# A change to a kernel

A Trainium2 kernel in raw Bass. Each change is traced through the code before it is run; then its result is given, and at the end why.

## The inputs

From the reference program:

~~~python
D_MODEL = 1024
BATCH = 1
SEQ = 128
DEPTH = 2
DEC_BATCH = 1
DEC_SEQ = 512
PAST_LEN = 256
GRID_W = 64
EPS = 1e-6
ROPE_THETA = 10000.0
BLOCK = 128
N_BRANCH = 3
A_HEADS = 8
A_NOPE = 64
A_ROPE = 32
A_QK = A_NOPE + A_ROPE
A_V = 64
Q_LORA = 384
KV_LORA = 256
B_GROUPS = 8
B_WIDTH = 512
B_CHUNK = 128
C_HEADS = 8
C_KV_HEADS = 2
C_GROUP = C_HEADS // C_KV_HEADS
C_HEAD_DIM = 64
WINDOW = 128
P_HEADS = 8
N_KEYS = 128
N_EXPERTS = N_KEYS * N_KEYS
P_QDIM = 256
P_TOPK = 16
TOKEN_BLOCK = 128
IN_SIZES = (Q_LORA, KV_LORA, A_ROPE, 2 * B_WIDTH, C_HEADS * C_HEAD_DIM,
            C_KV_HEADS * C_HEAD_DIM, C_KV_HEADS * C_HEAD_DIM, N_BRANCH * D_MODEL)
IN_DIM = sum(IN_SIZES)
IN_OFFSETS = tuple(sum(IN_SIZES[:i + 1]) for i in range(len(IN_SIZES) - 1))
kernel_name = 'hybrid_diffusion_prefix_trunk_step'
~~~

The reference program's inputs, by name, type and shape:

~~~text
x_prompt: float32 [1, 128, 1024]
x_sample: float32 [1, 512, 1024]
c: float32 [1, 1024]
cache_mla_ckv: float32 [1, 2, 256, 256]
cache_mla_krope: float32 [1, 2, 256, 32]
cache_swa_k: float32 [1, 2, 256, 2, 64]
cache_swa_v: float32 [1, 2, 256, 2, 64]
c_ctx: float32 [1024]
w_mod: float32 [2, 1024, 6144]
b_mod: float32 [2, 6144]
g_attn_norm: float32 [2, 1024]
w_in: float32 [2, 1024, 5536]
g_q_lora: float32 [2, 384]
w_uq: float32 [2, 384, 768]
g_kv_lora: float32 [2, 256]
w_ukv: float32 [2, 256, 1024]
g_qk_a_q: float32 [2, 96]
g_qk_a_k: float32 [2, 96]
w_o_a: float32 [2, 512, 1024]
g_v_b: float32 [2, 512]
w_s_b: float32 [2, 8, 128, 128]
b_s_b: float32 [2, 8, 128]
w_o_b: float32 [2, 512, 1024]
g_qk_c_q: float32 [2, 64]
g_qk_c_k: float32 [2, 64]
sink_c: float32 [2, 8]
w_o_c: float32 [2, 512, 1024]
w_out: float32 [2, 1024, 1024]
g_ffn_norm: float32 [2, 1024]
w_pq: float32 [2, 1024, 2048]
peer_keys: float32 [2, 8, 2, 128, 128]
peer_u: float32 [2, 16384, 1024]
peer_v: float32 [2, 16384, 1024]
~~~

## The kernel

This version passes the check below. Parts that the changes do not touch are left out, as marked.

~~~python
from contextlib import ExitStack
import concourse.bass as bass
from concourse import mybir
ALU = mybir.AluOpType
ACT = mybir.ActivationFunctionType
AX = mybir.AxisListType
F32 = mybir.dt.float32
U32 = mybir.dt.uint32
P = 128
D = 1024
L = 2
NT = 5
NKT = NT + 2
DK = D // P
EPS = 1e-6
H = 8
NOPE, ROPE, AQK = 64, 32, 96
QL, KVL = 384, 256
CD, CKV = 64, 2
TOPK = 16
NEXP = 128 * 128
SLOTS = H * TOPK
NEG = -1e30
LOW = -3.0e38
GELU_A = 0.7978845608028654
GELU_B = 0.044715
# ... lines 27 to 31 left out
NG = _at
UNIT = 2048
# ... lines 34 to 46 left out
UNO = {}
# ... lines 48 to 52 left out
NU = 3
# ... lines 54 to 61 left out
def norm_and_inputs(l):
    s = [("rows1", l)] + [("sqr", l, "n1", t) for t in TILES]
    s += [("n1", l, 0)]
    for t in TILES:
        s += [("n1", l, t + 1)] if t + 1 < NT else []
        s += [("hT1", l, t)]
    s += [("ctx", l)]
    for t in TILES:
        s += [("kv", l, t), ("sqr", l, "ckvN", t)]
    for t in TILES:
        s += [("cq", l, t), ("ckvN", l, t)]
    s += [("outlat", l), ("ckvT", l, 0)]
    for t in TILES:
        s += [("sqr", l, "cqN", t)]
    for k in range(NKT):
        s += [("ukv", l, k, 0), ("sqr", l, "kaN", k), ("ukv", l, k, 1)]
        s += [("cqN", l, k)] if k < NT else []
        s += [("ckvT", l, k + 1)] if k + 1 < NT else [("cqT", l, k + 1 - NT)]
        s += [("kaN", l, k)]
        s += [("kaT", l, k - 1)] if k else []
        s += [("u", l, k)] if k < NT else [("uq", l, k - NT, 0), ("uq", l, k - NT, 1), ("sqr", l, "qaN", k - NT)] + ([("qaN", l, k - NT - 1)] if k > NT else [])
    s += [("kaT", l, NKT - 1)]
    for t in range(NKT - NT, NT):
        s += [("cqT", l, t + 1)] if t + 1 < NT else []
        s += [("uq", l, t, 0), ("uq", l, t, 1), ("sqr", l, "qaN", t), ("qaN", l, t - 1)]
    for t in TILES:
        s += [("v", l, t), ("sqr", l, "vN", t)] + ([("vN", l, t - 1)] if t else [("qaN", l, NT - 1)])
    for t in TILES:
        s += [("kc", l, t)] + ([("vN", l, NT - 1)] if t == 0 else []) + [("sqr", l, "kcN", t)]
    for t in TILES:
        s += [("vm", l, t)]
    for t in TILES:
        s += [("qc", l, t), ("kcN", l, t), ("sqr", l, "qcN", t)] + ([("qcN", l, t - 1)] if t else [])
        s += {2: [("kcT", l, 0), ("kcT", l, 1)], 3: [("kcT", l, 2)], 4: [("kcT", l, 3), ("kcT", l, 4), ("qcN", l, 4)]}.get(t, [])
    return s + [("outkv", l)]
def attention(l):
    units = [(t, m, h) for t in TILES for m in range(2) for h in range(H)]
    n = len(units)
    s = [("qT", l, 0, 0)]
    for u in range(n + 2):
        if u < n:
            s += [("s", l) + units[u]]
        if 1 <= u <= n:
            s += [("PT", l) + units[u - 1]]
        if u % H == 5 and u + 3 < n:
            s += [("qT", l) + units[u + 3][:2]]
        if u >= 2:
            t, m, h = units[u - 2]
            s += [("O", l, t, m, h)]
            if h == H - 1:
                s += [("om", l, t, m)]
# ... lines 113 to 120 stand in the diff
    for bc in range(6):
        for t in tiles:
            s += [("g", l, bc, t), ("p", l, bc, t)]
    s += [("mT", l, tiles[0])]
    for j, t in enumerate(tiles):
        s += ([("mT", l, tiles[j + 1])] if j + 1 < len(tiles) else []) + [("o", l, t, 0)]
    for j, t in enumerate(tiles):
        s += [("o", l, t, 1), ("n2", l, t)]
        s += [("hT2", l, tiles[j - 1])] if j else []
    return s + [("hT2", l, tiles[-1])]
def route(l, gid, early=None):
    s = []
# ... lines 133 to 144 stand in the diff
def mod_items(l):
    s = []
# ... lines 147 to 228 stand in the diff
NUMBER = {}
_seen = {}
for _it in ITEMS:
    _seen[_it[0]] = _seen.get(_it[0], 0) + 1
    NUMBER[_it] = _seen[_it[0]]
ONE = ("mod", "kv", "cq", "ukv", "u", "uq", "v", "vm", "qc", "kc", "g", "p", "o", "ckvT", "cqT", "kcT", "sc", "pq", "sw")
PAIR = ("hT1", "hT2", "kaT", "mT", "qT", "s", "PT", "oT")
BANK, BEFORE, ACC_BEFORE = {}, {}, {}
_held = [()] * 8
_used = [-1] * 8
_open = False
def _take(it, bank, n):
    BANK[it] = 512 * bank
# ... lines 242 to 251 stand in the diff
        _open = False
        for _b in range(4):
            _held[_b] = (("ea",) + _it[1:], ("ex",) + _it[1:])
# ... lines 255 to 257 left out
    elif _k in PAIR:
        _take(_it, min((4, 6) if _open else (2, 4, 6), key=lambda b: max(_used[b:b + 2])), 2)
    elif _k in ONE:
        _take(_it, min(range(4, 8) if _open else range(2), key=lambda b: _used[b]), 1)
HEADS = [it for it in ITEMS if it[0] == "s"]
WIDTH = {"n1": (1, D), "ckvN": (1, KVL), "cqN": (1, QL), "kaN": (H, AQK), "qaN": (H, AQK), "vN": (1, 512), "kcN": (CKV, CD), "qcN": (H, CD)}
# ... lines 264 to 266 left out
for _it in ITEMS:
# ... lines 268 to 273 left out
MERGED_BEFORE = {}
_at = {}
for _it in ITEMS:
# ... lines 277 to 280 left out
def blocks_of(item):
# ... lines 282 to 299 left out
    if k == "pq":
        return [(l, item[2], ("pq", item[3] // 2, 0))]
    return []
LOADS = []
# ... lines 304 to 309 stand in the diff
            LOADS.append(_b)
        FINAL_ITEM[_b] = _it
NEXT_LOADS, SPACE, TURN = {}, [], []
_lying = [None] * NU
_turns = [0] * NU
for _n, _b in enumerate(LOADS):
    _r = min(range(NU), key=lambda r: -1 if _lying[r] is None else PLACE[FINAL_ITEM[_lying[r]]])
    if _lying[_r] is not None:
        NEXT_LOADS.setdefault(FINAL_ITEM[_lying[_r]], []).append(_n)
    _lying[_r] = _b
    _turns[_r] += 1
# ... lines 321 to 330 stand in the diff
    SAME[_n], _k = _at.get(_b, (None, 0))
    _at[_b] = (_n, _k + 1)
    TURN_OF[_n] = _k + 1
FIRST_IN = {(l, b): min(n for n in range(NSLOT) if BUF[n] == b and ETILES[n // SLOTS][0] == l) for l in range(L) for b in range(NBUF)}
# ... lines 335 to 343 stand in the diff
        semaphore = lambda n: ctx.enter_context(nc.semaphore(n))
        x = sb("x", [P, NT, D])
# ... lines 346 to 354 stand in the diff
        ss = sb("ss", [P, NSTAT])
        rstd = sb("rstd", [P, NSTAT])
        mhalf = sb("mhalf", [P, 1])
# ... lines 358 to 363 left out
        W0, HT0, R0 = NT * 1792, NT * 1792 + NU * UNIT, NT * 1792 + NU * UNIT + NT * D
        arena = sb("arena", [P, R0 + 22928])
        ar = lambda a, n: arena[:, a:a + n]
        at = lambda a, n: ar(R0 + a, n)
        zt = lambda t: ar(1792 * t, 1792)
        wring = [ar(W0 + r * UNIT, UNIT) for r in range(NU)]
        hT = lambda t: ar(HT0 + D * t, D).rearrange("p (k n) -> p k n", k=DK)
# ... lines 371 to 393 left out
        oT = lambda t: zt(t)[:, 0:1536].rearrange("p (k n) -> p k n", k=12)
# ... lines 395 to 399 left out
        scb = lambda q: at(18176 + QL * (q % 2), QL)
        cand = at(18944, 512)
        g2 = at(19456, D)
        cross = at(20480, D)
        diag = [at(21504 + P * r, P) for r in range(4)]
        index = [at(22016 + P * r, P).bitcast(U32) for r in range(2)]
        gate = [at(22272 + P * r, P) for r in range(2)]
# ... lines 407 to 413 stand in the diff
            _e[0] += n
            return arena[:, _e[0] - n:_e[0]]
        i16f = take(64)
        cv = take(32)
        ci = take(32).bitcast(U32)
        cab = take(64).bitcast(U32)
# ... lines 420 to 426 stand in the diff
        fps = ps[:, :, :].rearrange("p a n -> p (a n)")
        def psum(item):
            a = BANK[item]
            return fps[:, a:a + (D if item[0] in PAIR else 512)]
        modd = [nc.dram_tensor(f"mod_rows{l}", [2, 6144], F32, kind="Internal").ap() for l in range(L)]
        full_sem = {k: semaphore(f"full_{k}") for k in ONE + PAIR + ("O",)}
        ready_sem = {k: semaphore(f"ready_{k}") for k in ONE + PAIR + (
            "consts", "ex", "ew", "n1", "ckvN", "cqN", "kaN", "qaN", "vN", "kcN", "qcN", "om", "n2", "tk1", "tk2", "tkx", "tkg", "ea")}
        full = lambda *item: (full_sem[item[0]], NUMBER[item])
        ready = lambda *item: (ready_sem[item[0]], NUMBER[item])
        x_in, const_in, consts_in, cond_in = semaphore("x_in"), semaphore("const_in"), semaphore("consts_in"), semaphore("cond_in")
        cond_sig, cond_ready, const_ready = semaphore("cond_sig"), semaphore("cond_ready"), semaphore("const_ready")
        w_land = [semaphore(f"w_land{b}") for b in range(NU)]
        bmod_in, mod_stored = semaphore("bmod_in"), [semaphore(f"mod_stored{b}") for b in range(2)]
        rows1_in, rows2_in, g2_in = semaphore("rows1_in"), semaphore("rows2_in"), semaphore("g2_in")
        ctx_in, keys_in = semaphore("ctx_in"), semaphore("keys_in")
        sums_ready, mean_ready, root_ready = semaphore("sums_ready"), semaphore("mean_ready"), semaphore("root_ready")
        latents_stored, kv_stored, y_stored = semaphore("latents_stored"), semaphore("kv_stored"), semaphore("y_stored")
        max_ready = semaphore("max_ready")
# ... lines 446 to 452 stand in the diff
        def h2_of_slot(n):
            return h2(ETILES[n // SLOTS][1])
        block = ctx.enter_context(nc.Block())
        @block.sync
        def _(sp):
            def load(n):
                l, _, name = LOADS[n]
                _, at, size = UNO[name]
                src = ins["weights"][l:l + 1, at:at + P * size].rearrange("a (p n) -> (a p) n", p=P)
                sp.dma_start(wring[SPACE[n]][:, 0:size], src).then_inc(w_land[SPACE[n]], 16)
            row = lambda name, l: ins[name][l:l + 1]
            to_all = lambda r: r.partition_broadcast(P).rearrange("p a n -> p (a n)")
            for item in ITEMS:
                kind = item[0]
                l = item[1] if len(item) > 1 else None
                if kind == "start":
                    sp.dma_start(cond[:], ins["cond"]).then_inc(cond_in, 16)
# ... lines 470 to 486 stand in the diff
                    n = l * 6 + c
                    if n >= 2:
                        sp.wait_ge(mod_stored[n % 2], 16 * (n // 2))
                    if l and c < 2:
                        sp.wait_ge(dot_done, 2 * SLOTS)
                    src = row("b_mod", l)[:, c * D:(c + 1) * D].partition_broadcast(2).rearrange("p a n -> p (a n)")
                    sp.dma_start(modrow(c), src).then_inc(bmod_in, 16)
                elif kind == "modst":
                    c = item[2]
                    sp.wait_ge(*ready("mod", l, 2 * c + 1))
                    sp.dma_start(modd[l][:, c * D:(c + 1) * D], modrow(c)).then_inc(mod_stored[c % 2], 16)
                elif kind == "rows1":
                    for e in range(2):
                        sp.wait_ge(mod_stored[e], 16 * (3 * l + 1))
                    if l:
                        sp.wait_ge(*ready("n2", 0, NT - 1))
                        sp.wait_ge(*full("sc", 0, LAST_GROUP, 15))
# ... lines 504 to 544 left out
            sp.wait_ge(y_stored, 16 * NT)
            sp.wait_ge(latents_stored, 32 * L)
            sp.wait_ge(kv_stored, 32 * L)
        @block.gpsimd
        def _(pool):
# ... lines 550 to 552 left out
            for item in ITEMS:
                if item[0] == "sqr":
                    number, a = STAT[item[1:]]
                    cols, width = WIDTH[item[2]]
                    pool.wait_ge(sums_ready, number)
                    nc.gpsimd.tensor_scalar(ss[:, a:a + cols], ss[:, a:a + cols], 1.0 / width, EPS, ALU.mult, ALU.add).then_inc(mean_ready, 1)
                    pool.wait_ge(mean_ready, number)
                    nc.gpsimd.tensor_tensor(rstd[:, a:a + cols], ss[:, a:a + cols], mhalf[:].to_broadcast([P, cols]), ALU.pow).then_inc(root_ready, 1)
                elif item[0] == "qT" and item[2:] == (0, 0):
                    l = item[1]
# ... lines 563 to 574 stand in the diff
                            in_offset=bass.IndirectOffsetOnAxis(ap=index[n // SLOTS % 2][:, slot:slot + 1], axis=0)
                        ).then_inc(row_land[BUF[n]], 16)
        @block.tensor
        def _(pe):
            MM = nc.tensor.matmul
            TR = nc.tensor.transpose
            landed = set()
            def weight(b):
                if b not in landed:
                    landed.add(b)
# ... lines 585 to 604 stand in the diff
                        w = weight(blocks[k // 4]).rearrange("p (k n) -> p k n", k=4)
                        last = MM(dst[0:2, :], cond[:, k, :], w[:, k % 4, :], start=k == 0, stop=k == DK - 1)
                    done(last)
# ... lines 608 to 614 stand in the diff
                    done(last)
                elif kind == "hT2":
                    t = item[2]
                    pe.wait_ge(*ready("n2", l, t))
# ... lines 619 to 621 left out
                elif kind in ("kv", "cq", "u", "v", "qc", "kc"):
                    t = item[2]
# ... lines 624 to 630 stand in the diff
                    for k in range(2):
                        last = TR(dst[:, k * P:(k + 1) * P], z0(t)[:, k * P:(k + 1) * P], ident[:])
# ... lines 633 to 677 left out
                elif kind == "qT":
# ... lines 679 to 682 left out
                    else:
                        pe.wait_ge(*ready("qcN", l, t))
# ... lines 685 to 688 left out
                elif kind == "s":
                    t, m, h = item[2:]
                    ks = unit_tiles(t, m)
                    w, g = (AQK, h) if m == 0 else (CD, h // (H // CKV))
                    run = kaT if m == 0 else kcT
# ... lines 694 to 699 stand in the diff
                            pe.wait_ge(*ready("consts", l))
                        elif (t, m) == (0, 1):
                            pe.wait_ge(*ready("kcT", l, NT - 1))
# ... lines 703 to 724 left out
                elif kind == "O":
# ... lines 726 to 729 left out
                    dst = psum(("O", l, t, m, 0))
# ... lines 731 to 734 left out
                elif kind == "oT":
                    t, j = item[2:]
                    pe.wait_ge(*ready("om", l, t, j))
                    if j == 0:
                        pe.wait_ge(ob_ready, NUMBER[("vm", l, t)])
                        pieces = [otok[:, k * P:(k + 1) * P] for k in range(4)] + [zt(t)[:, k * P:(k + 1) * P] for k in range(4)]
                    else:
                        pieces = [otok[:, 512 + k * P:512 + (k + 1) * P] for k in range(4)]
                    for k, src in enumerate(pieces):
                        last = TR(dst[:, k * P:(k + 1) * P], src, ident[:])
# ... lines 745 to 757 stand in the diff
                    t = item[2]
                    pe.wait_ge(merge_ready, NUMBER[("p", l, 5, t)])
                    for k in range(DK):
                        last = TR(dst[:, k * P:(k + 1) * P], merged(t)[:, k * P:(k + 1) * P], ident[:])
                    done(last)
# ... lines 763 to 769 stand in the diff
                elif kind == "pq":
                    gid, q = item[2:]
                    ts = GROUPS[gid]
                    n = len(ts)
                    if q == 0:
# ... lines 775 to 781 stand in the diff
                    gid, q = item[2:]
                    if q == 0 and gid == 0:
                        pe.wait_ge(keys_in, 16 * (l + 1))
                    pe.wait_ge(*ready("pq", l, gid, q))
                    for j in range(len(GROUPS[gid])):
# ... lines 787 to 810 stand in the diff
                    for h in range(2):
                        lo, to = 64 * h, 64 * (1 - h)
# ... lines 813 to 815 left out
        def _(act):
            A = nc.scalar.activation
            act.wait_ge(cond_in, 16)
            A(csig[:], cond[:].rearrange("p k s -> p (k s)"), ACT.Tanh, scale=0.5).then_inc(cond_sig, 1)
            for item in ITEMS:
# ... lines 821 to 903 left out
                elif kind == "pq":
                    gid, q = item[2:]
                    n = len(GROUPS[gid]) * P
                    out(A(pqb(q)[:, 0:n], src[:, 0:n], ACT.Copy))
                elif kind == "sc":
# ... lines 909 to 920 stand in the diff
                    e = l * NT + t
                    act.wait_ge(slot_used, SLOTS * (e + 1))
                    if e:
# ... lines 924 to 945 stand in the diff
            TT, TS, STT = V.tensor_tensor, V.tensor_scalar, V.scalar_tensor_tensor
            V.memset(iota[:], 0.0)
# ... lines 948 to 955 left out
            TS(cflat, csig[:], 0.5, None, ALU.mult).then_inc(cond_ready, 1)
# ... lines 957 to 993 left out
            def top16(vals, inds, src, tmp):
                V.max(vals[:, 0:8], src)
                dve.drain()
                V.max_index(inds[:, 0:8], vals[:, 0:8], src)
                V.match_replace(tmp, vals[:, 0:8], src, LOW)
                dve.drain()
                V.max(vals[:, 8:16], tmp)
                dve.drain()
                V.max_index(inds[:, 8:16], vals[:, 8:16], tmp)
            heads_of = lambda a, h: a.rearrange("p (h n) -> p h n", h=h)
            wide = [P, 2, 16, 16]
            c4 = cand.rearrange("p (h a b) -> p h a b", h=2, a=16)
            cv3 = cv.rearrange("p (h k) -> p h k", h=2)
            for item in ITEMS:
                kind = item[0]
# ... lines 1009 to 1017 stand in the diff
                    done(last)
                    dve.drain()
                elif kind == "mod":
# ... lines 1021 to 1025 left out
                    row = modrow(c)[:, b % 2 * 512:(b % 2 + 1) * 512]
# ... lines 1027 to 1179 left out
                elif kind == "n2":
# ... lines 1181 to 1185 left out
                    STT(h2(t), x[:, t, :], r1[:], rows2[min(t, 1)][1], ALU.mult, ALU.mult)
                    dve.drain()
# ... lines 1188 to 1254 stand in the diff
                    dve.wait_ge(slot_used, SLOTS * (e + 1))
                    if t < 2:
                        dve.wait_ge(g2_in, 16 * (2 * l + t + 1))
# ... lines 1258 to 1262 left out
                elif kind == "ew":
                    t = item[2]
                    for c in range(2):
                        half = slice(c * 512, (c + 1) * 512)
                        dve.wait_ge(*full("sw", l, t, c))
                        TT(sq[:, half], psum(("sw", l, t, c)), g2[:, half], ALU.mult).then_inc(ready_sem["sw"], 1)
# ... lines 1269 to 1275 left out
        kind, b, k = name
        blocks = lambda w: w.reshape(-1, P, w.shape[1]).transpose(1, 0, 2)
        w_in = a["w_in"][l]
        first = {"cq": (0, 384), "kv": (384, 672), "u": (672, 1184), "v": (1184, 1696), "qc": (1696, 2208), "kc": (2208, 2464)}
        if kind in first:
# ... lines 1281 to 1304 left out
        for name, (_, at, size) in UNO.items():
# ... lines 1306 to 1324 left out
    mask = np.stack([np.where(k >= q, 0.0, NEG), np.where(k <= q, 0.0, NEG)], axis=1).astype(np.float32)
    pos = np.arange(4 * P)
    row, col = (pos // 64).astype(np.float32), (pos % 64).astype(np.float32)
# ... lines 1328 to 1333 left out
    rope = np.concatenate(parts, axis=1).astype(np.float32).reshape(4, P, 96).transpose(1, 0, 2)
# ... lines 1335 to 1339 left out
def kernel(**inputs):
# ... lines 1341 to 1344 left out
    ins = {n: nc.dram_tensor(f"in_{n}", v.shape, mybir.dt.from_np(v.dtype), kind="ExternalInput").ap() for n, v in arrays.items()}
    outs = {n: nc.dram_tensor(f"out_{n}", s, F32, kind="ExternalOutput").ap() for n, s in _OUTS.items()}
# ... lines 1347 to 1349 left out
~~~

## The check

Each version is built for the chip and then run in the instruction-level simulator with its race detector on. The run must end, and the outputs must be finite and agree with the reference within bounds. A version can fail by a data race, a semaphore race, a deadlock, NaN or inf, wrong values, a read of memory that it has not written, or a refusal by the build. The simulator fills memory that was never written with NaN and refuses most reads of bytes that still belong to an earlier tile.

## Change 1, to the kernel above

~~~diff
--- before.py
+++ after.py
@@ -113,8 +113,9 @@
             if m == 0 and h == 1 and t:
                 s += [("oT", l, t - 1, 0), ("oT", l, t - 1, 1)]
     return s + [("oT", l, NT - 1, 0), ("oT", l, NT - 1, 1), ("rows2", l), ("keys", l), ("g2", l, 0)]
-def turn(l, t, u):
-    return [("tk2", l, t, u), ("tkx", l, t, u), ("tkg", l, t, u)]
+def turn(l, t, u, alone):
+    s = [("tk2", l, t, u, j) for j in range(6)]
+    return s + ([("tkx", l, t, u), ("tkg", l, t, u)] if alone else [])
 def merge(l, gid):
     tiles = GROUPS[gid]
     s = []
@@ -133,12 +134,12 @@
     for q in range(17):
         s += [("pq", l, gid, q)] if q < 16 else []
         if q:
-            s += [("sc", l, gid, q - 1), ("tk1", l, gid, q - 1)]
+            s += [("sc", l, gid, q - 1)] + [("tk1", l, gid, q - 1, j) for j in range(len(GROUPS[gid]))]
         if q and q % 4 == 0 and early is not None:
-            s += turn(l, early, q // 4 - 1)
+            s += turn(l, early, q // 4 - 1, True)
     return s
 def choose(l, t):
-    return [i for u in range(4) for i in turn(l, t, u)]
+    return [i for u in range(4) for i in turn(l, t, u, False)] + [("tkx", l, t, 0), ("tkg", l, t, 0)]
 GROUPS = {0: (0, 1), 1: (2, 3, 4)}
 LAST_GROUP = max(GROUPS)
 GROUP_OF = {t: g for g, ts in GROUPS.items() for t in ts}
@@ -147,82 +148,67 @@
     for c in range(6):
         s += [("bmod", l, c), ("mod", l, 2 * c), ("mod", l, 2 * c + 1), ("modst", l, c)]
     return s
-GRP = 2
-NGRP = SLOTS // GRP
 ETILES = [(l, t) for l in range(L) for t in range(NT)]
-def tensor_cost(item):
+def pieces(items):
+    s = []
+    for i in items:
+        n = {"g": 4, "o": 4, "p": 2, "pq": 4}.get(i[0], 1)
+        s += [("part", i, j, n) for j in range(n - 1)] + [i]
+    return s
+def cost(item):
     k = item[0]
-    n = len(GROUPS[item[2]]) if k in ("pq", "sc", "tk1") else 1
-    return {"mod": 7.0, "hT2": 1.2, "g": 7.0, "p": 3.5, "mT": 1.2, "o": 7.0, "pq": 2.0 * n, "sc": .25 * n,
-            "n2": 3.0, "tk2": 9.0, "tk1": 1.0 * n}.get(k, 0.0)
-class Spread:
+    if k == "part":
+        k, n = item[1][0], len(GROUPS[item[1][2]]) if item[1][0] == "pq" else 1
+    else:
+        n = len(GROUPS[item[2]]) if k in ("pq", "sc") else 1
+    return {"mod": 7.0, "hT2": 1.2, "g": 1.76, "p": 1.76, "mT": 1.2, "o": 1.76, "pq": .5 * n, "sc": .25 * n,
+            "n2": 3.0, "tk2": 1.5, "tk1": 1.0}.get(k, 0.1)
+class Line:
     def __init__(self):
-        self.items = []
-        self.dotted = self.weighted = self.added = 0
-        self.later = []
-    def weigh(self):
-        self.items.append(("Ewt", self.weighted))
-        self.weighted += 1
-    def add(self):
-        self.items.append(("Emm", self.added))
-        self.added += 1
-        if self.added % NGRP == 0:
-            l, t = ETILES[self.added // NGRP - 1]
-            self.items += [("ea", l, t), ("ex", l, t)]
-            after = [("ew", l, t)]
-            if t == 0:
-                after.append(("g2", l, 1))
-            if l == L - 1:
-                after.append(("y", t))
-            self.later = [[("sw", l, t, 0), ("sw", l, t, 1)] + after]
-    def group(self):
-        if self.later:
-            self.items += self.later.pop(0)
-        self.items.append(("E", self.dotted))
-        self.dotted += 1
-        if self.dotted - self.weighted > 1:
-            self.weigh()
-        if self.weighted - self.added > 1:
-            self.add()
-    def flush(self):
-        while self.weighted < self.dotted:
-            self.weigh()
-        while self.added < self.weighted:
-            self.add()
-        while self.later:
-            self.items += self.later.pop(0)
-    def stretch(self, front, groups):
-        total = sum(tensor_cost(i) for i in front)
-        at = put = 0
-        for i in front:
-            while put < groups and at * groups >= (put + 0.5) * total:
-                self.group()
-                put += 1
-            self.items.append(i)
-            at += tensor_cost(i)
-        while put < groups:
-            self.group()
-            put += 1
-SEAM = 6
+        self.points = []
+    def put(self, at, items):
+        self.points += [(at, i) for i in items]
+    def spread(self, a, b, items):
+        total = sum(cost(i) for i in items)
+        at = 0.0
+        for i in items:
+            at += cost(i)
+            self.points.append((a + (b - a) * at / total, i))
+    def slots(self, l):
+        n = l * NT * SLOTS
+        for s in range(NT * SLOTS):
+            self.put(s, [("E", n + s)])
+            self.put(s + .4, [("Ea", n + s)])
+            self.put(s + LAG, [("Emm", n + s)])
+        for t in range(NT):
+            end = (t + 1) * SLOTS - 1 + LAG
+            self.put(end + .1, [("ea", l, t), ("ex", l, t)])
+            after = [("sw", l, t, 0), ("sw", l, t, 1), ("ew", l, t)] + ([("g2", l, 1)] if t == 0 else []) + ([("y", t)] if l == L - 1 else [])
+            self.put(end + 2.1, after)
+    def items(self):
+        return [i for _, i in sorted(self.points, key=lambda p: p[0])]
+LAG = 1.6
 def schedule():
-    s = Spread()
-    s.items += [("start",), ("consts", 0)] + mod_items(0)
+    s = [("start",), ("consts", 0)] + mod_items(0)
     for l in range(L):
-        s.items += norm_and_inputs(l) + attention(l) + merge(l, 0)
+        s += norm_and_inputs(l) + attention(l) + merge(l, 0)
         r = route(l, 0, 0)
         at = r.index(("pq", l, 0, 6))
-        s.items += r[:at]
-        s.stretch(r[at:], 6)
-        s.stretch(choose(l, 1) + merge(l, 1) + route(l, 1), 2 * NGRP - SEAM - 12 - 6)
-        s.stretch(choose(l, 2), 12)
-        s.stretch([], SEAM + 2)
-        s.stretch(choose(l, 3), 16)
-        beneath = [("consts", 1)] + mod_items(1) if l == 0 else []
-        s.stretch(beneath, NGRP - 16)
-        s.stretch(choose(l, 4), 16)
-        s.stretch([], 2 * NGRP - 18)
-        s.flush()
-    return s.items
+        s += r[:at]
+        line = Line()
+        line.slots(l)
+        line.spread(-2, 16, pieces(r[at:]))
+        line.spread(20, 110, choose(l, 1))
+        line.spread(16, 232, pieces(merge(l, 1) + route(l, 1)))
+        line.spread(232, 250, choose(l, 2))
+        line.spread(262, 330, choose(l, 3))
+        if l == 0:
+            line.spread(300, 560, mod_items(1))
+        line.spread(390, 460, choose(l, 4))
+        s += line.items()
+        if l == 0:
+            s += [("consts", 1)]
+    return s
 ITEMS = schedule()
 PLACE = {it: i for i, it in enumerate(ITEMS)}
 assert len(PLACE) == len(ITEMS)
@@ -242,10 +228,14 @@
     BEFORE[it] = sorted({h for b in range(bank, bank + n) for h in _held[b]})
     for b in range(bank, bank + n):
         _held[b] = (("om",) + it[1:4] if it[0] == "O" else it,)
-        _used[b] = PLACE[it]
+        _used[b] = max(PLACE[it], PLACE.get(("part", it, 0, 2), 0), PLACE.get(("part", it, 0, 4), 0))
 for _it in ITEMS:
     _k = _it[0]
-    if _k == "Emm" and _it[1] % (NT * NGRP) == 0:
+    if _k == "part" and _it[2] == 0:
+        _it, _k = _it[1], _it[1][0]
+    elif _it in BANK or _k == "part":
+        continue
+    if _k == "Emm" and _it[1] % (NT * SLOTS) == 0:
         _open = True
         ACC_BEFORE[_it[1]] = sorted({h for b in range(4) for h in _held[b]})
     elif _k == "ew" and _it[2] == NT - 1:
@@ -304,6 +294,8 @@
 LOAD_NO = {}
 FINAL_ITEM = {}
 for _it in ITEMS:
+    if _it[0] == "part":
+        _it = _it[1]
     for _b in blocks_of(_it):
         if _b not in LOAD_NO:
             LOAD_NO[_b] = len(LOADS)
@@ -321,10 +313,13 @@
     SPACE.append(_r)
     TURN.append(_turns[_r])
 NSLOT = len(ETILES) * SLOTS
-NBUF = 8
+NBUF = 9
 BUF = []
-for _l, _t in ETILES:
-    BUF += [(s % 4 if _t == 0 and s < 16 else (s + 4) % 5 if _t == 0 else (s + 2) % 5 if _t == 1 else s % NBUF) for s in range(SLOTS)]
+for _l in range(L):
+    BUF += [s % 5 for s in range(20)]
+    BUF += [s % 6 for s in range(236)]
+    BUF += [(s + 2) % 6 for s in range(4)]
+    BUF += [(s + 6) % 9 for s in range(380)]
 SAME, TURN_OF = {}, {}
 _at = {}
 for _n, _b in enumerate(BUF):
@@ -335,9 +330,11 @@
 FINAL_IN = {(l, b): max(n for n in range(NSLOT) if BUF[n] == b and ETILES[n // SLOTS][0] == l) for l in range(L) for b in range(NBUF)}
 for _e, (_l, _t) in enumerate(ETILES):
     if _e >= 2:
-        assert PLACE[("tk2", _l, _t, 0)] > PLACE[("Emm", NGRP * (_e - 1) - 1)]
-    for _u in range(4):
-        assert PLACE[("tkg", _l, _t, _u)] < PLACE[("E", NGRP * _e + 16 * _u)]
+        assert PLACE[("tk2", _l, _t, 0, 0)] > PLACE[("Emm", SLOTS * (_e - 1) - 1)]
+    assert PLACE[("tkg", _l, _t, 0)] < PLACE[("E", SLOTS * _e)]
+    if _t == 0:
+        for _u in range(4):
+            assert PLACE[("tkg", _l, _t, _u)] < PLACE[("E", SLOTS * _e + 32 * _u)]
 def build(nc, ins, outs):
     with ExitStack() as ctx:
         sb = lambda n, s, d=F32: ctx.enter_context(nc.sbuf_tensor(n, s, d))
@@ -346,9 +343,10 @@
         sq = sb("sq", [P, D])
         ident = sb("ident", [P, P])
         ones = sb("ones", [1, P])
-        mask = sb("mask", [P, 2, P])
-        rope = sb("rope", [P, 4, 96])
-        gains = sb("gains", [P, NG])
+        front = sb("front", [P, NG + 2 * P + 4 * 96])
+        gains = front[:, 0:NG]
+        mask = front[:, NG:NG + 2 * P].rearrange("p (s n) -> p s n", s=2)
+        rope = front[:, NG + 2 * P:NG + 2 * P + 4 * 96].rearrange("p (t n) -> p t n", t=4)
         bs = sb("bs", [P, H])
         cond = sb("cond", [P, DK, 2])
         csig = sb("csig", [P, DK * 2])
@@ -407,7 +405,7 @@
         h2 = lambda t: zt(t)[:, 0:D]
         top_v = lambda t: zt(t)[:, 1024:1280]
         top_i = lambda t: zt(t)[:, 1280:1536].bitcast(U32)
-        ring = [at(2048 * r, 2048) for r in range(4)] + [ar(HT0, 2048), ar(HT0 + 2048, 2048), at(8192, 2048), at(10240, 2048)]
+        ring = [at(2048 * r, 2048) for r in range(4)] + [front[:, 0:2048], ar(HT0, 2048), ar(HT0 + 2048, 2048), at(8192, 2048), at(10240, 2048)]
         tmpk = [sq[:, 256 * r:256 * (r + 1)] for r in range(2)]
         _e = [R0 + 22528]
         def take(n):
@@ -420,7 +418,7 @@
         cabf = take(64)
         sel = take(64)
         esum = take(8)
-        dots, dsq, dlin, dth, dgate, wts = (take(8) for _ in range(6))
+        dots, gel, wts = (take(16) for _ in range(3))
         assert _e[0] <= R0 + 22928
         ps = ctx.enter_context(nc.psum_tensor("ps", [P, 8, 512], F32))
         acc = [ps[:, 2 * h:2 * h + 2, :].rearrange("p a n -> p (a n)") for h in range(2)]
@@ -446,7 +444,7 @@
         ob_ready = semaphore("ob_ready")
         merge_ready = semaphore("merge_ready")
         row_land = [semaphore(f"row_land{b}") for b in range(NBUF)]
-        dot_done, tanh_done, wts_done = semaphore("dot_done"), semaphore("tanh_done"), semaphore("wts_done")
+        dot_done, masks_in = semaphore("dot_done"), semaphore("masks_in")
         diag_done, slot_used, acc_free = semaphore("diag_done"), semaphore("slot_used"), semaphore("acc_free")
         def block_in(b):
             return wring[SPACE[LOAD_NO[b]]][:, 0:UNO[b[2]][2]]
@@ -470,17 +468,17 @@
                     for n in range(NU):
                         load(n)
                     sp.dma_start(ident[:], ins["ident"]).then_inc(const_in, 16)
-                    sp.dma_start(mask[:], ins["mask"]).then_inc(const_in, 16)
-                    sp.dma_start(rope[:], ins["rope"]).then_inc(const_in, 16)
+                    sp.dma_start(mask, ins["mask"]).then_inc(masks_in, 16)
+                    sp.dma_start(rope, ins["rope"]).then_inc(masks_in, 16)
                     for t in range(NT):
                         src = ins["x_prompt"][0] if t == 0 else ins["x_sample"][0, (t - 1) * P:t * P, :]
                         sp.dma_start(x[:, t, :], src).then_inc(x_in, 16)
                 elif kind == "consts":
                     if l:
-                        sp.wait_ge(*ready("oT", 0, NT - 1, 1))
-                        sp.wait_ge(*ready("qcN", 0, NT - 1))
-                        sp.wait_ge(ob_ready, NT)
-                    sp.dma_start(gains[:], to_all(row("gains", l))).then_inc(consts_in, 16)
+                        sp.wait_ge(slot_used, FINAL_IN[0, 4] + 1)
+                        sp.dma_start(mask, ins["mask"]).then_inc(masks_in, 16)
+                        sp.dma_start(rope, ins["rope"]).then_inc(masks_in, 16)
+                    sp.dma_start(gains, to_all(row("gains", l))).then_inc(consts_in, 16)
                     sp.dma_start(bs[:], row("b_s", l).rearrange("a p n -> (a p) n")).then_inc(consts_in, 16)
                 elif kind == "bmod":
                     c = item[2]
@@ -563,12 +561,14 @@
                     for n in range(l * NT * SLOTS, (l + 1) * NT * SLOTS):
                         t, slot = n // SLOTS % NT, n % SLOTS
                         if slot % 32 == 0:
-                            pool.wait_ge(*ready("tk2", l, t, slot // 32))
+                            pool.wait_ge(*ready("tk2", l, t, slot // 32, 5))
+                        if n == FIRST_IN[l, BUF[n]] and BUF[n] == 4:
+                            pool.wait_ge(*ready("oT", l, NT - 1, 1))
                         if SAME[n] is not None:
                             pool.wait_ge(slot_used, SAME[n] + 1)
-                        if n == FIRST_IN[l, BUF[n]] and BUF[n] == 4:
+                        if n == FIRST_IN[l, BUF[n]] and BUF[n] == 5:
                             pool.wait_ge(*full("pq", l, GROUP_OF[1], 15))
-                        if n == FIRST_IN[l, BUF[n]] and BUF[n] in (5, 6, 7):
+                        if n == FIRST_IN[l, BUF[n]] and BUF[n] in (6, 7, 8):
                             pool.wait_ge(*full("pq", l, LAST_GROUP, 15))
                         pool.indirect_dma_start(
                             out=ring[BUF[n]], out_offset=None, in_=ins["experts"],
@@ -585,20 +585,27 @@
                     n = LOAD_NO[b]
                     pe.wait_ge(w_land[SPACE[n]], 16 * TURN[n])
                 return block_in(b)
-            def project(dst, lhs, blocks, cols):
-                for k in range(DK):
+            def project(dst, lhs, blocks, cols, steps):
+                for k in steps:
                     w = weight(blocks[k // 4]).rearrange("p (k n) -> p k n", k=4)
                     last = MM(dst[:, 0:cols], lhs[:, k, :], w[:, k % 4, :], start=k == 0, stop=k == DK - 1)
                 return last
             pe.wait_ge(cond_ready, 1)
             for item in ITEMS:
+                if item[0] == "part":
+                    _, item, piece, count = item
+                else:
+                    count = {"g": 4, "o": 4, "p": 2, "pq": 4}.get(item[0], 1) if (("part", item, 0, 2) in PLACE or ("part", item, 0, 4) in PLACE) else 1
+                    piece = count - 1
                 kind = item[0]
                 l = item[1] if len(item) > 1 else None
                 if item in BANK:
-                    for before in BEFORE[item]:
-                        pe.wait_ge(*ready(*before))
+                    if piece == 0:
+                        for before in BEFORE[item]:
+                            pe.wait_ge(*ready(*before))
                     dst = psum(item)
-                done = lambda op: op.then_inc(full_sem[kind], 1)
+                done = lambda op: op.then_inc(full_sem[kind], 1) if piece == count - 1 else op
+                steps = lambda n: range(piece * n // count, (piece + 1) * n // count)
                 blocks = blocks_of(item)
                 if kind == "mod":
                     for k in range(DK):
@@ -608,7 +615,7 @@
                 elif kind == "hT1":
                     t = item[2]
                     if t == 0 and l == 0:
-                        pe.wait_ge(const_in, 16 * 3)
+                        pe.wait_ge(const_in, 16)
                     pe.wait_ge(*ready("n1", l, t))
                     for k in range(DK):
                         last = TR(dst[:, k * P:(k + 1) * P], hbuf(t)[:, k * P:(k + 1) * P], ident[:])
@@ -624,7 +631,7 @@
                     if kind == "kv":
                         pe.wait_ge(*ready("hT1", l, t))
                     cols = {"kv": 288, "cq": QL, "kc": 256}.get(kind, 512)
-                    done(project(dst, hT(t), blocks, cols))
+                    done(project(dst, hT(t), blocks, cols, steps(DK)))
                 elif kind == "ckvT":
                     t = item[2]
                     pe.wait_ge(*ready("ckvN", l, t))
@@ -694,6 +701,7 @@
                     if h == 0:
                         pe.wait_ge(*ready("qT", l, t, m))
                         if (t, m) == (0, 0):
+                            pe.wait_ge(masks_in, 32 * (l + 1))
                             pe.wait_ge(*ready("kaT", l, CTX[-1]))
                             pe.wait_ge(ctx_in, 64 * (l + 1))
                             pe.wait_ge(const_ready, 1)
@@ -745,13 +753,13 @@
                     done(last)
                 elif kind == "g":
                     bc, t = item[2:]
-                    done(project(dst, hT(t), blocks, 512))
+                    done(project(dst, hT(t), blocks, 512, steps(DK)))
                 elif kind == "p":
                     bc, t = item[2:]
                     if bc == 0:
                         pe.wait_ge(*ready("oT", l, t, 1))
                     w = weight(blocks[0]).rearrange("p (k n) -> p k n", k=4)
-                    for k in range(4):
+                    for k in steps(4):
                         last = MM(dst, oT(t)[:, 4 * (bc // 2) + k, :], w[:, k, :], start=k == 0, stop=k == 3)
                     done(last)
                 elif kind == "mT":
@@ -763,7 +771,7 @@
                 elif kind == "o":
                     t, c = item[2:]
                     pe.wait_ge(*ready("mT", l, t))
-                    for k in range(DK):
+                    for k in steps(DK):
                         w = weight(blocks[k // 4]).rearrange("p (k n) -> p k n", k=4)
                         last = MM(dst, merged(t)[:, k * P:(k + 1) * P], w[:, k % 4, :], start=k == 0, stop=k == DK - 1)
                     done(last)
@@ -775,7 +783,7 @@
                         pe.wait_ge(*ready("hT2", l, ts[-1]))
                     w = weight(blocks[0]).rearrange("p (k n) -> p k n", k=16)
                     out = dst[:, 0:n * P].rearrange("p (t n) -> p t n", t=n)
-                    for k in range(DK):
+                    for k in steps(DK):
                         last = MM(out, w[:, q % 2 * 8 + k, :], hT_of(ts)[:, :, k, :], start=k == 0, stop=k == DK - 1)
                     done(last)
                 elif kind == "sc":
@@ -787,24 +795,22 @@
                         last = MM(dst[:, j * P:(j + 1) * P], pqb(q)[:, j * P:(j + 1) * P], keys[:, q, :], start=True, stop=True)
                     done(last)
                 elif kind == "Emm":
-                    n = GRP * item[1]
+                    n = item[1]
                     e, s = divmod(n, SLOTS)
                     if s == 0 and e % NT:
                         pe.wait_ge(acc_free, e)
                         pe.wait_ge(*ready("ex", *ETILES[e - 1]))
                     elif s == 0:
-                        for before in ACC_BEFORE[item[1]]:
+                        for before in ACC_BEFORE[n]:
                             pe.wait_ge(*ready(*before))
-                    for odd in range(2):
-                        pe.wait_ge(row_land[BUF[n + odd]], 16 * TURN_OF[n + odd])
-                    pe.wait_ge(diag_done, n + 2)
+                    pe.wait_ge(row_land[BUF[n]], 16 * TURN_OF[n])
+                    pe.wait_ge(diag_done, n + 1)
                     for c in range(2):
-                        for odd in range(2):
-                            for h in range(2):
-                                lo, to = 64 * h, 64 * (h ^ odd)
-                                last = MM(acc[h][to:to + 64, c * 512:(c + 1) * 512], diag[(n + odd) % 4][lo:lo + 64, lo:lo + 64],
-                                          ring[BUF[n + odd]][lo:lo + 64, D + c * 512:D + (c + 1) * 512], start=s == 0, stop=s == SLOTS - 2)
-                    last.then_inc(slot_used, 2)
+                        for h in range(2):
+                            lo, to = 64 * h, 64 * (h ^ (n % 2))
+                            last = MM(acc[h][to:to + 64, c * 512:(c + 1) * 512], diag[n % 4][lo:lo + 64, lo:lo + 64],
+                                      ring[BUF[n]][lo:lo + 64, D + c * 512:D + (c + 1) * 512], start=s < 2, stop=s >= SLOTS - 2)
+                    last.then_inc(slot_used, 1)
                 elif kind == "sw":
                     t, c = item[2:]
                     pe.wait_ge(*ready("ex", l, t))
@@ -909,12 +915,14 @@
                     gid, q = item[2:]
                     n = len(GROUPS[gid]) * P
                     if q >= 2:
-                        act.wait_ge(*ready("tk1", l, gid, q - 2))
+                        act.wait_ge(*ready("tk1", l, gid, q - 2, len(GROUPS[gid]) - 1))
                     out(A(scb(q)[:, 0:n], src[:, 0:n], ACT.Copy))
                 elif kind == "tkx":
                     t, u = item[2:]
-                    act.wait_ge(*ready("tk2", *item[1:]))
-                    g = gate[(l * NT + t) % 2][:, u * 32:(u + 1) * 32]
+                    act.wait_ge(*ready("tk2", l, t, u if t == 0 else 3, 5))
+                    g = gate[(l * NT + t) % 2]
+                    if t == 0:
+                        g = g[:, u * 32:(u + 1) * 32]
                     out(A(g, g, ACT.Exp))
                 elif kind == "ex":
                     t = item[2]
@@ -924,22 +932,17 @@
                         act.wait_ge(*full("sw", *ETILES[e - 1], 1))
                     A(cross[0:64, :], acc[1][0:64, :], ACT.Copy)
                     out(A(cross[64:128, :], acc[0][64:128, :], ACT.Copy))
-                elif kind == "E":
-                    n = GRP * item[1]
-                    c = n % 8
-                    act.wait_ge(dot_done, n + GRP)
-                    A(dsq[:, c:c + GRP], dots[:, c:c + GRP], ACT.Square, scale=(GELU_A * GELU_B) ** 0.5)
-                    A(dlin[:, c:c + GRP], dots[:, c:c + GRP], ACT.Copy, scale=GELU_A)
+                elif kind == "Ea":
+                    n = item[1]
+                    c, s = n % 16, n % SLOTS
+                    act.wait_ge(dot_done, n + 1)
+                    A(gel[:, c:c + 1], dots[:, c:c + 1], ACT.Gelu_apprx_tanh)
                     act.drain()
-                    for s in range(c, c + GRP):
-                        last = A(dth[:, s:s + 1], dsq[:, s:s + 1], ACT.Tanh, scale=dots[:, s:s + 1], bias=dlin[:, s:s + 1])
-                    last.then_inc(tanh_done, 1)
-                elif kind == "Ewt":
-                    act.wait_ge(wts_done, item[1] + 1)
-                    for n in (GRP * item[1], GRP * item[1] + 1):
-                        if n >= 4:
-                            act.wait_ge(slot_used, n - 3)
-                        A(diag[n % 4], ident[:], ACT.Copy, scale=wts[:, n % 8:n % 8 + 1]).then_inc(diag_done, 1)
+                    A(wts[:, c:c + 1], gel[:, c:c + 1], ACT.Copy, scale=gate[n // SLOTS % 2][:, s:s + 1])
+                    act.drain()
+                    if n >= 4:
+                        act.wait_ge(slot_used, n - 3)
+                    A(diag[n % 4], ident[:], ACT.Copy, scale=wts[:, c:c + 1]).then_inc(diag_done, 1)
         @block.vector
         def _(dve):
             V = nc.vector
@@ -1009,9 +1012,11 @@
                 l = item[1] if len(item) > 1 else None
                 done = lambda op: op.then_inc(ready_sem[kind], 1)
                 if kind == "start":
-                    dve.wait_ge(const_in, 16 * 3)
+                    dve.wait_ge(const_in, 16)
+                    dve.wait_ge(masks_in, 32)
                 elif kind == "consts":
                     dve.wait_ge(consts_in, 32 * (l + 1))
+                    dve.wait_ge(masks_in, 32 * (l + 1))
                     for name, d in (("qa", AQK), ("qc", CD)):
                         a, n = GAINS[name]
                         last = TS(gains[:, a:a + n], gains[:, a:a + n], float(d) ** -0.5, None, ALU.mult)
@@ -1188,67 +1193,63 @@
                     done(TT(h2(t), h2(t), rows2[min(t, 1)][2], ALU.add))
                     dve.drain()
                 elif kind == "tk1":
-                    gid, q = item[2:]
+                    gid, q, j = item[2:]
+                    t = GROUPS[gid][j]
                     dve.wait_ge(*ready("sc", l, gid, q))
-                    for j, t in enumerate(GROUPS[gid]):
-                        top16(top_v(t)[:, q * 16:(q + 1) * 16], top_i(t)[:, q * 16:(q + 1) * 16], scb(q)[:, j * P:(j + 1) * P], tmpk[j % 2][:, 0:P])
+                    top16(top_v(t)[:, q * 16:(q + 1) * 16], top_i(t)[:, q * 16:(q + 1) * 16], scb(q)[:, j * P:(j + 1) * P], tmpk[j % 2][:, 0:P])
                     done(dve.drain())
                 elif kind == "tk2":
-                    t, u = item[2:]
+                    t, u, j = item[2:]
                     e0 = l * NT + t
-                    if u == 0 and e0 >= 2:
-                        dve.wait_ge(slot_used, SLOTS * (e0 - 1))
-                    v4 = top_v(t)[:, u * 64:(u + 1) * 64].rearrange("p (h e k) -> p h e k", h=2, e=2)
-                    TT(c4, v4[:, :, 0, :].unsqueeze(3).to_broadcast(wide), v4[:, :, 1, :].unsqueeze(2).to_broadcast(wide), ALU.add)
-                    V.tensor_copy(i16f, top_i(t)[:, u * 64:(u + 1) * 64])
-                    dve.drain()
-                    for h in range(2):
+                    fi = i16f.rearrange("p (h e k) -> p h e k", h=2, e=2)
+                    if j == 0:
+                        if u == 0 and e0 >= 2:
+                            dve.wait_ge(slot_used, SLOTS * (e0 - 1))
+                        v4 = top_v(t)[:, u * 64:(u + 1) * 64].rearrange("p (h e k) -> p h e k", h=2, e=2)
+                        TT(c4, v4[:, :, 0, :].unsqueeze(3).to_broadcast(wide), v4[:, :, 1, :].unsqueeze(2).to_broadcast(wide), ALU.add)
+                        V.tensor_copy(i16f, top_i(t)[:, u * 64:(u + 1) * 64])
+                    elif j < 3:
+                        h = j - 1
                         top16(cv[:, h * 16:(h + 1) * 16], ci[:, h * 16:(h + 1) * 16], cand[:, h * 256:(h + 1) * 256], tmpk[h])
-                    dve.drain()
-                    TT(heads_of(gate[e0 % 2][:, u * 32:(u + 1) * 32], 2), cv3, cv3[:, :, 0:1].to_broadcast([P, 2, 16]), ALU.subtract)
-                    TS(cab[:, 0:32], ci, 4, None, ALU.logical_shift_right)
-                    TS(cab[:, 32:64], ci, 15, None, ALU.bitwise_and)
-                    dve.drain()
-                    V.tensor_copy(cabf, cab)
-                    dve.drain()
-                    fi = i16f.rearrange("p (h e k) -> p h e k", h=2, e=2)
-                    for e in range(2):
+                    elif j == 3:
+                        TT(heads_of(gate[e0 % 2][:, u * 32:(u + 1) * 32], 2), cv3, cv3[:, :, 0:1].to_broadcast([P, 2, 16]), ALU.subtract)
+                        TS(cab[:, 0:32], ci, 4, None, ALU.logical_shift_right)
+                        TS(cab[:, 32:64], ci, 15, None, ALU.bitwise_and)
+                        dve.drain()
+                        V.tensor_copy(cabf, cab)
+                    else:
+                        e = j - 4
                         pos = heads_of(cabf[:, e * 32:(e + 1) * 32], 2)
                         TT(c4, pos.unsqueeze(3).to_broadcast(wide), iota[:].unsqueeze(1).unsqueeze(1).to_broadcast(wide), ALU.is_equal)
                         dve.drain()
                         TT(c4, c4, fi[:, :, e, :].unsqueeze(2).to_broadcast(wide), ALU.mult)
                         dve.drain()
                         V.tensor_reduce(sel[:, e * 32:(e + 1) * 32], cand.rearrange("p (n a) -> p n a", a=16), AX.X, ALU.add)
-                        dve.drain()
-                    STT(sel[:, 0:32], sel[:, 0:32], 128.0, sel[:, 32:64], ALU.mult, ALU.add)
-                    dve.drain()
-                    done(TS(index[e0 % 2][:, u * 32:(u + 1) * 32], sel[:, 0:32], float(l * NEXP), None, ALU.add))
-                    dve.drain()
+                    if j == 5:
+                        dve.drain()
+                        STT(sel[:, 0:32], sel[:, 0:32], 128.0, sel[:, 32:64], ALU.mult, ALU.add)
+                        dve.drain()
+                        TS(index[e0 % 2][:, u * 32:(u + 1) * 32], sel[:, 0:32], float(l * NEXP), None, ALU.add)
+                    done(dve.drain())
                 elif kind == "tkg":
                     t, u = item[2:]
-                    g3 = heads_of(gate[(l * NT + t) % 2][:, u * 32:(u + 1) * 32], 2)
+                    g3 = heads_of(gate[(l * NT + t) % 2], H)
+                    if t == 0:
+                        g3 = g3[:, 2 * u:2 * u + 2, :]
+                    n = 2 if t == 0 else H
                     dve.wait_ge(*ready("tkx", *item[1:]))
-                    V.tensor_reduce(esum[:, 0:2], g3, AX.X, ALU.add)
-                    dve.drain()
-                    V.reciprocal(esum[:, 0:2], esum[:, 0:2])
-                    dve.drain()
-                    done(STT(g3, g3, 0.5, esum[:, 0:2].unsqueeze(2).to_broadcast([P, 2, TOPK]), ALU.mult, ALU.mult))
+                    V.tensor_reduce(esum[:, 0:n], g3, AX.X, ALU.add)
+                    dve.drain()
+                    V.reciprocal(esum[:, 0:n], esum[:, 0:n])
+                    dve.drain()
+                    done(TT(g3, g3, esum[:, 0:n].unsqueeze(2).to_broadcast([P, n, TOPK]), ALU.mult))
                     dve.drain()
                 elif kind == "E":
-                    n0 = GRP * item[1]
-                    c = n0 % 8
-                    for n in range(n0, n0 + GRP):
-                        dve.wait_ge(row_land[BUF[n]], 16 * TURN_OF[n])
-                        V.tensor_tensor_reduce(out=sq[:], in0=ring[BUF[n]][:, 0:D], in1=h2_of_slot(n), scale=1.0, scalar=0.0,
-                                               op0=ALU.mult, op1=ALU.add, accum_out=dots[:, n % 8:n % 8 + 1]).then_inc(dot_done, 1)
-                        dve.drain()
-                    s = n0 % SLOTS
-                    TT(dgate[:, c:c + GRP], dots[:, c:c + GRP], gate[n0 // SLOTS % 2][:, s:s + GRP], ALU.mult)
-                    dve.drain()
-                elif kind == "Ewt":
-                    c = GRP * item[1] % 8
-                    dve.wait_ge(tanh_done, item[1] + 1)
-                    STT(wts[:, c:c + GRP], dth[:, c:c + GRP], 1.0, dgate[:, c:c + GRP], ALU.add, ALU.mult).then_inc(wts_done, 1)
+                    n = item[1]
+                    dve.wait_ge(row_land[BUF[n]], 16 * TURN_OF[n])
+                    V.tensor_tensor_reduce(out=sq[:], in0=ring[BUF[n]][:, 0:D], in1=h2_of_slot(n), scale=1.0, scalar=0.0,
+                                           op0=ALU.mult, op1=ALU.add, accum_out=dots[:, n % 16:n % 16 + 1]).then_inc(dot_done, 1)
+                    dve.drain()
                 elif kind == "ea":
                     t = item[2]
                     e = l * NT + t
~~~

### Trace

1. Hunks in diff order.
- `turn`/`choose`/`route`: `tk2` becomes six items, `tk1` one per tile; `tkx`/`tkg` run once per tile for t > 0.
- `Spread` becomes `Line`; `pieces` splits `g`, `o`, `p`, `pq`; slots become `E`, `Ea`, `Emm` at s, s+.4, s+1.6.
- Bank loop: a split item takes its bank at part 0. Loads: parts map to their item.
- `NBUF` 9, new `BUF`, new asserts. `front` merges gains, mask and rope and becomes `ring[4]`; old buffers 4..7 become 5..8.
- `dots`, `gel`, `wts` are 16 wide; `masks_in` is new; `tanh_done` and `wts_done` go.
- SP `consts`, Pool waits, PE pieces, PE `Emm`, ACT `Ea`, DVE `tk1`/`tk2`/`tkg`/`E` follow.

2. Can a wait name a later item? All engines walk `ITEMS`, so each wait must look backwards. `E` n needs the row whose load waits `slot_used, SAME[n] + 1`. The shortest reuse distance is 5, so `Emm` n-5 lies at n-3.4, before n. `Ea` n at n+.4 waits for `dot_done, n + 1` (`E` n) and `slot_used, n - 3` (`Emm` n-4 at n-2.4). `Emm` n at n+1.6 waits `diag_done, n + 1`. All look backwards.

3. Does a split item straddle the opening of the accumulator? `Emm` 0 waits on every holder of banks 0..3 in `ACC_BEFORE`. A `pq` with part 0 before it and its last piece after it would be waited on by the PE before the PE finished it. Costs in `r[at:]`: each `pq` is 4 × 1.0, `sc` .5, two `tk1` 2.0, so 6.5 per q for q = 6..15, 65 in all. The q = 16 tail is 2.5 and three turns are 9.2 each, 27.6. Total 95.1 over 18 slots. `Emm` 0 at 1.6 corresponds to 3.6 × 95.1 / 18 = 19.02. Cumulatively q = 6 ends at 6.5 and q = 7 at 13.0; `pq` 8 has pieces at 14, 15, 16, 17, `sc` 7 is at 17.5, and `tk1` at 18.5 and 19.5. So 19.02 falls between two `tk1` items. `pq` 8 is complete and `sc` 7 issued. No cycle, and layer 1 has the same numbers.

4. Can another item take a bank under a half-finished one? `_used[b] = max(PLACE[it], ...)` is the place of the last piece, so that bank is the least attractive. Interleaved takers are `sw` pairs at 128t+2.7, and three other banks remain. `mod_items(1)` begin at 300, after the pieces end at 232. `PAIR` items are never between parts of one item. `_open` clears at `ew` of tile 4, 642.7, after every `mod`.

5. Piece arithmetic: `steps(8)` with count 4 gives 0-1, 2-3, 4-5, 6-7; `steps(4)` with count 2 gives 0-1, 2-3. `start=k == 0` and `stop` fall in the first and last piece. `done` increments on the last piece only, and `NUMBER` counts the whole item once. Unsplit `merge(l, 0)` has count 1. `FINAL_ITEM` is the whole item, so a weight unit is not released early.

6. Ring sequence per layer: 20 + 236 + 4 + 380 = 640. Slots 250..255 use 2,3,4,5,0,1; 256..259 use 2,3,4,5; 260.. use 6,7,8,0,1. Buffer 5 first appears at slot 25 and waits for `pq` 15 of group 0, at place below 16. Buffers 6 to 8 first appear at 260 and wait for `pq` 15 of group 1, by 232. The renumbered conditions fit the old memory: HT0 was 4 and is 5. Hidden SP lines might use `FINAL_IN` by number; those lines are left out.

7. Front as a row buffer. The load into `front` waits `ready("oT", l, NT - 1, 1)`. Are gain, mask and rope readers all done? `oT` waits `om`, hence all `s`, hence `qT`, hence `qcN`; its j == 0 waits `ob_ready` to the last `vm`. That covers the three waits removed from `consts`. For the refill, SP waits `slot_used, FINAL_IN[0, 4] + 1`; that `Emm` followed its diag, hence its `E`, so both halves are read. Readers of the refill wait: DVE `consts_in`, `masks_in` 64; PE `masks_in, 32 * (l + 1)`. The row needs 2048 columns: NG + 640, so NG must be at least 1408. NG's lines are left out; the visible norm widths 384 + 256 + 96 + 96 + 512 + 64 + 64 make 1472, giving 2112.

8. `masks_in`: two loads reach 32 and two more 64; the later pair is issued only after a chain through PE slots, so after the 32 waits. `const_in` now has only `ident`, and both waits ask 16. Closed.

9. `dots` reuse: `E` n overwrites column n%16, last read by `Ea` n-16. At slot 260, a fresh buffer 6, earlier `E` 259 on buffer 5 already required slot 253 used, thus `Ea` 253 done, beyond 244. At slot 640, buffer 0's last layer-0 use is within nine slots of the end. `gel` and `wts` are ACT only, with `act.drain()` between write and read. `diag` is guarded by `slot_used`.

10. Weight value: formerly (1+tanh)·dot·0.5·gate/sum. Now `Gelu_apprx_tanh` of the dot times gate with `TT(g3, g3, 1/sum)`: the half is inside the gelu. The Trainium skill names a `gelu_apprx_tanh` table, so the function exists. A `[P,1]` scale with Copy was already the form of the diag write.

11. `Emm` accumulation: slot 0 writes `acc[0]` rows 0-63 and `acc[1]` rows 64-127, slot 1 the other halves. With `start=s < 2` each half starts once; the Trainium skill's PSUM page clears bits only in the quadrants written, so slot 1's start leaves slot 0's sum alone. Last slots 126 and 127 stop. For the next tile, `ea` and `ex` lie at 128t+.7, before `Emm` 128t at 128t+1.6, which waits `acc_free` and `ex`.

12. `tk2` pieces: what survives between them is `cand`, `i16f`, `cv`, `ci`, `cabf`, `sel`. `E` in between writes `sq`, whose `tmpk` use stays within one piece. Each piece ends in `done(dve.drain())`, which orders the next. Do two tiles' choices overlap? Windows: up to 16, 20-110, 232-250, 262-330, 390-460; no. Merge scratch now runs beside choose(1); its lines are left out, though the printed addresses place `cand` at 18944..19456 between `scb` and `g2`.

13. `gate` and `index` reuse: e0 = 2 waits 128 uses (`Emm` 127 at 128.6, `tk2` after 232); e0 = 3 at 262 against 256.6; e0 = 4 at 390 against 384.6. `tkg` ends by 110, 250, 330, 460, before 128, 256, 384, 512, so the asserts hold. For tile 0 all four `tkg` are by 16, before 32u; `tkg` 0 precedes `E` 0. `Ea` reads `gate` after `dot_done`, which follows the drained `tkg`.

14. No fault is found. The candidate most able to break it is `ACC_BEFORE` meeting a split `pq`, closed by the 19.02 of step 3; the riskiest new access is the row load into `front`, closed by the `oT` wait and the `slot_used` wait in `consts`. The remaining doubt is hidden lines, chiefly numbered buffer uses. The forecast is a pass.

Verdict before the run: it passes the check (chance of passing: 77 in 100).

### Result

The version passed the check. It also gave the right result on a Trainium2 chip.

## Why change 1 passed

A near version failed with a data race:

~~~text
RaceCondition: Single-core race (core 0)
WRITE(arena) without proper synchronization with prior op READ(arena) which is Activation instruction #1156, but this WRITE is only synchronized with Activation instructions through #1155.
Prior Instruction I-23451 : ACT Activation wait:S[dot_done]>=259 out=[dt.float32@arena_set+43090:[[43152, 128], [1, 1]]] in=[dt.float32@arena_set+43082:[[43152, 128], [1, 1]], 0, 1, 0] func=ActivationFunctionType.Gelu_apprx_tanh 
[cut]
~~~

From that version to this one:

~~~diff
--- before.py
+++ after.py
@@ -419,5 +419,5 @@
         sel = take(64)
         esum = take(8)
-        dots, gel, wts = (take(8) for _ in range(3))
+        dots, gel, wts = (take(16) for _ in range(3))
         assert _e[0] <= R0 + 22928
         ps = ctx.enter_context(nc.psum_tensor("ps", [P, 8, 512], F32))
@@ -935,5 +935,5 @@
                 elif kind == "Ea":
                     n = item[1]
-                    c, s = n % 8, n % SLOTS
+                    c, s = n % 16, n % SLOTS
                     act.wait_ge(dot_done, n + 1)
                     A(gel[:, c:c + 1], dots[:, c:c + 1], ACT.Gelu_apprx_tanh)
@@ -1249,5 +1249,5 @@
                     dve.wait_ge(row_land[BUF[n]], 16 * TURN_OF[n])
                     V.tensor_tensor_reduce(out=sq[:], in0=ring[BUF[n]][:, 0:D], in1=h2_of_slot(n), scale=1.0, scalar=0.0,
-                                           op0=ALU.mult, op1=ALU.add, accum_out=dots[:, n % 8:n % 8 + 1]).then_inc(dot_done, 1)
+                                           op0=ALU.mult, op1=ALU.add, accum_out=dots[:, n % 16:n % 16 + 1]).then_inc(dot_done, 1)
                     dve.drain()
                 elif kind == "ea":
~~~

It could most easily have broken at the reuse of `dots`. `E` n on DVE overwrites a column that `Ea` on ACT reads in its Gelu, and change 1 removed `dve.wait_ge(tanh_done, item[1] + 1)`, the direct DVE wait on ACT that guarded these columns in the earlier kernel. What remains is indirect: the row for `E` n was loaded after `pool.wait_ge(slot_used, SAME[n] + 1)`, and the `Emm` counted there waited for the diagonal that `Ea` writes.

With nine buffers in rotation that chain proves only slot n-9. Sixteen columns need only `Ea` n-16, so it suffices.

The near version had eight columns, needing n-8. Its message names a Gelu waiting `S[dot_done]>=259`, so n = 258, column 2 (43082, with `gel` eight further at 43090). The unnamed write is likely `E` 266. Its buffer 3 was last used by slot 257; `ew` of tile 1, behind `sw` at 258.7, also proves only `Emm` 257, at 258.6. This fits "through #1155": the last ACT instruction of `Ea` 257 comes just before Gelu 258.

The rule, from the message, is that a write must be synchronized after the prior read on the other engine; `n % 16` with `take(16)` meets it.

The trace in hindsight. The forecast was right. Step 9 decided it: it asked for `Ea` n-16 and found slot 253 proved at slot 260, beyond 244, and a reuse within nine slots at 640 (buffer 0 was last used at 632, eight back). It did not write out the steady distance of nine, first met at 263 after 254, but the margin covers it. Step 14 named `ACC_BEFORE` meeting a split `pq` as the candidate most able to break it and the row load into `front` as the riskiest new access; the near run points at `dots`. No step's conclusion is false, though the opening of step 2 is too broad: Pool issues all of a layer's rows in one loop at its first `qT` item, and its waits there name later items. Steps 6, 7 and 12 touched left-out lines: other uses of `FINAL_IN`, the value of NG, and merge scratch beside `choose(l, 1)`. The pass settles these for this version in the check, and the separate chip run gave the right result.

To carry over. When a direct wait between two engines is removed and a small column ring is left guarded only by buffer reuse, compare the ring's length with the reuse distance of the steady rotation: here eight columns against nine buffers raced, and sixteen did not.
